# A change to a kernel

A Trainium2 kernel in Tile for eight cores. Each change is traced through the code before it is run; then its result is given, and at the end why.

## The inputs

From the reference program:

~~~python
D_MODEL = 1024
BATCH = 1
SEQ = 2048
DEPTH = 1
CHUNK = 64
Q_BLOCK = 128
EPS = 1e-6
FOX_HEADS = 8
FOX_HD = 64
FOX_W = FOX_HEADS * FOX_HD
MLA_HEADS = 8
MLA_NOPE = 64
MLA_ROPE = 32
MLA_V = 64
Q_LORA = 256
KV_LORA = 128
ROPE_THETA = 10000.0
MLA_W = MLA_HEADS * MLA_V
MIX_W = FOX_W + MLA_W
IN_SIZES = (FOX_W, FOX_W, FOX_W, FOX_HEADS, Q_LORA, KV_LORA, MLA_ROPE)
IN_COLS = int(sum(IN_SIZES))
IN_SPLITS = [int(s) for s in np.cumsum(IN_SIZES)[:-1]]
D_FF = 4 * D_MODEL
kernel_name = "hymba_fox_mla_sqrelu_block"
_drawn_inputs = setup_float32
def setup_float32(seed: int = 0) -> dict:
    key = jax.random.key(0)
    ks = jax.random.split(key, 16)
    L = DEPTH
    def w(k, shape, fan_in):
        return jax.random.normal(k, shape, jnp.float32) * fan_in ** -0.5
    def gain(k, shape):
        return 1.0 + 0.05 * jax.random.normal(k, shape, jnp.float32)
    return {
        "x": jax.random.normal(ks[0], (BATCH, SEQ, D_MODEL), jnp.float32),
        "g_mix": gain(ks[1], (L, D_MODEL)),
        "w_in": w(ks[2], (L, D_MODEL, IN_COLS), D_MODEL),
        "b_f": 3.0 + 0.5 * jax.random.normal(ks[3], (L, FOX_HEADS), jnp.float32),
        "g_q": gain(ks[4], (L, Q_LORA)),
        "w_q_up": w(ks[5], (L, Q_LORA, MLA_HEADS * (MLA_NOPE + MLA_ROPE)), Q_LORA),
        "g_kv": gain(ks[6], (L, KV_LORA)),
        "w_kv_up": w(ks[7], (L, KV_LORA, MLA_HEADS * (MLA_NOPE + MLA_V)), KV_LORA),
        "w_o": w(ks[8], (L, MIX_W, D_MODEL), MIX_W),
        "g_mlp": gain(ks[9], (L, D_MODEL)),
        "w_ff1": w(ks[10], (L, D_MODEL, D_FF), D_MODEL),
        "w_ff2": w(ks[11], (L, D_FF, D_MODEL), D_FF),
        "g_final": gain(ks[12], (D_MODEL,)),
    }
def setup_float32(seed=0):
    import zlib
    import numpy as np
    out = dict(_drawn_inputs(seed))
    spreads = {}
    factors = {'g_mix': 2.825, 'g_q': 8.0, 'g_kv': 8.0, 'g_mlp': 4.827}
    for name, (base, spread) in spreads.items():
        noise = np.random.default_rng([zlib.crc32(name.encode()), seed]).standard_normal(out[name].shape)
        drawn = base * np.exp(spread * noise) if base else spread * noise
        out[name] = __import__('jax').numpy.asarray(drawn.astype(out[name].dtype))
    for name, factor in factors.items():
        out[name] = (out[name] * factor).astype(out[name].dtype)
    return out
def setup_inputs():
    return {k: jnp.asarray(v).astype(jnp.bfloat16) for k, v in setup_float32(0).items()}
~~~

## The kernel

This version passes the check below.

~~~python
from contextlib import ExitStack
import numpy as np
import concourse.bass as bass
from concourse import mybir
from concourse.replica_groups import get_cc_xor_peer_info
F32 = mybir.dt.float32
F16 = mybir.dt.float16
BF = mybir.dt.bfloat16
ALU = mybir.AluOpType
ACT = mybir.ActivationFunctionType
AX = mybir.AxisListType
SAFE = 1e-30
GROUPS = [list(range(8))]
def input_shard_spec():
    return {}
def _consts():
    pos = np.arange(2048, dtype=np.float32)
    inv = (np.float32(10000.0) ** (-np.arange(16, dtype=np.float32) / np.float32(16))).astype(np.float32)
    ang = (pos[:, None] * inv[None, :]).astype(np.float32)
    cos, sin = np.cos(ang).astype(np.float32), np.sin(ang).astype(np.float32)
    c32 = np.concatenate([cos, cos], axis=1).T
    s32 = np.concatenate([sin, sin], axis=1).T
    csT = np.stack([np.tile(c32, (4, 1)), np.tile(s32, (4, 1))], axis=1).reshape(128, 4096)
    csR = np.concatenate([cos, cos, -sin, sin], axis=1).copy()
    ident = np.eye(128, dtype=np.float32)
    q = np.arange(128)[:, None]
    k = np.arange(128)[None, :]
    mf = np.where(k > q, -1e30, 0.0).astype(np.float32)
    mm = np.where((k // 64) > (q // 64), -1e30, 0.0).astype(np.float32)
    big = np.concatenate([ident, mf, mm], axis=1)
    a = np.arange(16) % 2 * 8 + np.arange(16) // 2
    U = (a[:, None] < a[None, :]).astype(np.float32)
    augf = np.zeros((33, 8, 2, 2, 128), np.float32)
    augf[0, :, 0], augf[1, :, 0] = -64.0, -1.0
    augf[2, :, 1], augf[3, :, 1] = 64.0, 1.0
    augf[32, :, 1] = -1.0
    augm = np.zeros((2, 8, 2, 2, 128), np.float32)
    augm[0, :, 1] = -1.0
    augm[1, :, 0, :, 0:64] = 1.0
    augm[1, :, 1, :, 64:128] = -60000.0
    augf, augm = (a.transpose(0, 2, 1, 3, 4) for a in (augf, augm))
    return csT, csR, big, U, augf.reshape(33, 4096), augm.reshape(2, 4096)
def kernel(tc, ins, outs):
    nc = tc.nc
    out = outs[0]
    csT, csR, big_np, U_np, augf_np, augm_np = _consts()
    with ExitStack() as es:
        def sb(name, bufs=1, **kw):
            return es.enter_context(tc.sbuf_pool(name=name, bufs=bufs, **kw))
        main = sb("main")
        qkp = tc.sbuf_pool(name="qk", bufs=1, side="right")
        qk = qkp.__enter__()
        ps = {
            n: es.enter_context(tc.psum_pool(name=f"ps_{n}", bufs=k)) for n, k in (("s", 2), ("g", 2), ("a", 2), ("m", 1), ("f", 1))
        }
        PE, POOL, DVE, ACTE = (getattr(mybir.EngineType, n) for n in ("PE", "Pool", "DVE", "Activation"))
        def pt(n, shape=(128, 512), dt=F32):
            return ps[n].tile(list(shape), dt, name=n)
        turn = [0]
        def pany():
            turn[0] += 1
            return pt("sga"[turn[0] % 3])
        qkf = qk.tile([128, 2, 8, 2, 128], F16, name="QKF")
        qkm = qk.tile([128, 2, 8, 2, 128], F16, name="QKM")
        QKF, QKM = (a[:].rearrange("p w r t i -> p r w t i") for a in (qkf, qkm))
        VALL = qk.tile([128, 8, 2, 2, 65], F16, name="VALL")
        FALL = main.tile([16, 128], F32, name="FALL")
        OTA = main.tile([128, 8, 128], F16, name="OTA")
        OTB = main.tile([128, 8, 128], F16, name="OTB")
        OT = [OTA, OTB]
        YA = nc.dram_tensor("ya", [8, 128, 1024], BF)
        ccs = ExitStack()
        cc = ccs.enter_context(
            tc.collective(
                replica_groups=GROUPS,
                sems=9,
                shared_outs=[qkf[0:64], qkm[0:96], VALL[:], FALL[:], OTA[:], OTB[:], YA[:, :, :]],
            )
        )
        def after(ins, dep):
            if dep is not None:
                tc.add_manual_dep(
                    ins.ins, dep.ins.name,
                    mybir.DependencyInfo(mybir.DependencyClass.Sync, mybir.DependencyReason.DATA), reason="paced load",
                )
        d_big = nc.inline_tensor(big_np.astype(mybir.dt.np(BF)), name="cbig")
        d_U = nc.inline_tensor(U_np, name="cU")
        d_csT = nc.inline_tensor(csT, name="ccsT")
        d_csR = nc.inline_tensor(csR, name="ccsR")
        d_augf = nc.inline_tensor(augf_np.astype(np.float16), name="caugf")
        d_augm = nc.inline_tensor(augm_np.astype(np.float16), name="caugm")
        p1 = tc.sbuf_pool(name="p1", bufs=1, side="right")
        p1c = p1.__enter__()
        bigc = main.tile([128, 384], BF, name="bigc")
        win = p1c.tile([128, 8, 1960], BF, name="win")
        win_d = ins["w_in"][0].rearrange("(k p) c -> p k c", p=128)
        xs = [main.tile([128, 1024], BF, name=f"x{t}") for t in range(2)]
        gall = p1c.tile([19, 128], BF, name="gall")
        warm = p1c.tile([128, 512], BF, name="warm")
        nc.vector.memset(warm[:], 0.0)
        nc.vector.memset(qkf[96:128], 0.0)
        nc.vector.memset(qkm[96:128], 0.0)
        pid = nc.scalar.partition_id()
        for t in range(2):
            nc.scalar.dma_start(out=xs[t][:], in_=ins["x"][0, bass.ds(pid * 128 + t * 1024, 128), :])
        nc.sync.dma_start(out=bigc[:], in_=d_big[:, :])
        nc.sync.dma_start(out=gall[0:8], in_=ins["g_mix"][0].rearrange("(k p) -> k p", p=128))
        nc.sync.dma_start(out=gall[8:10], in_=ins["g_q"][0].rearrange("(k p) -> k p", p=128))
        nc.sync.dma_start(out=gall[10:11], in_=ins["g_kv"][0].rearrange("(k p) -> k p", p=128))
        nc.sync.dma_start(out=gall[11:19], in_=ins["g_mlp"][0].rearrange("(k p) -> k p", p=128))
        nc.sync.dma_start(out=win[:, :, 1536:1960], in_=win_d[:, :, 1536:1960])
        csr = p1c.tile([128, 2, 64], F32, name="csr")
        cst = p1c.tile([128, 2, 2, 128], F32, name="cst")
        bf_ = main.tile([8, 1], F32, name="bf")
        bfh = main.tile([8, 1], BF, name="bfh")
        U = p1c.tile([16, 16], F32, name="U")
        gfin = main.tile([128, 1024], BF, name="gfin")
        pid_g = nc.gpsimd.partition_id()
        nc.gpsimd.dma_start(out=csr[:], in_=d_csR[:, :].rearrange("(t r) c -> r t c", t=2)[bass.ds(pid_g * 128, 128), :, :])
        nc.sync.dma_start(out=bfh[:], in_=ins["b_f"][0].rearrange("(k p) -> k p", p=1))
        for lo in (0, 256, 512, 768):
            nc.sync.dma_start(out=win[:, :, lo:lo + 256], in_=win_d[:, :, lo:lo + 256])
        nc.gpsimd.dma_start(
            out=cst[:].rearrange("p w t i -> p (w t) i"),
            in_=d_csT[:, :].rearrange("c (w r) -> c w r", w=4)[:, :, bass.ds(pid_g * 128, 128)],
        )
        wqr = p1c.tile([128, 2, 8, 96], BF, name="wqr")
        wkr = p1c.tile([128, 8, 2, 64], BF, name="wkr")
        wqn = p1c.tile([128, 2, 512], BF, name="wqn")
        wqp = p1c.tile([128, 2, 2, 256], BF, name="wqp")
        wkv = p1c.tile([128, 2, 8, 64], BF, name="wkv")
        nc.sync.dma_start(
            out=wqr[:].rearrange("p k h c -> p k (h c)"), in_=ins["w_q_up"][0].rearrange("(k p) c -> p k c", p=128)
        )
        nc.sync.dma_start(out=wkr[:].rearrange("p h w d -> p (h w d)"), in_=ins["w_kv_up"][0])
        nc.sync.dma_start(out=U[:], in_=d_U[:, :])
        nc.sync.dma_start(out=qkf[64:97].rearrange("p w r t i -> p (w r t i)"), in_=d_augf[:, :])
        for n, row in enumerate((96, 127)):
            nc.sync.dma_start(out=qkm[row:row + 1].rearrange("p w r t i -> p (w r t i)"), in_=d_augm[n:n + 1, :])
        nc.sync.dma_start(out=win[:, :, 1024:1536], in_=win_d[:, :, 1024:1536])
        idb = bigc[:, 0:128]
        maskf = bigc[:, 128:256]
        maskm = bigc[:, 256:384]
        id16 = main.tile([128, 128], F16, name="id16")
        gT = main.tile([128, 19], F32, name="gT")
        gm, glat, gml = gT[:, 0:8], gT[:, 8:11], gT[:, 11:19]
        mhalf = main.tile([128, 2], F32, name="mhalf")
        one = main.tile([128, 1], F16, name="one")
        ones16 = p1c.tile([16, 128], F32, name="ones16")
        sV = p1c.tile([128, 8, 2, 2, 65], F16, name="sV")
        wA = sb("wA")
        wo = wA.tile([128, 8, 1024], BF, name="wo")
        W1 = [wA.tile([128, 8, 1024], BF, name=f"W1_{c}") for c in range(3)]
        junk = p1c.tile([128, 1024], BF, name="junk")
        def rms(ss, n):
            r = main.tile([128, n], F32, name="rstd", bufs=4)
            nc.gpsimd.tensor_scalar(out=r[:], in0=ss[:], scalar1=1e-6, scalar2=None, op0=ALU.add)
            nc.gpsimd.tensor_tensor(out=r[:], in0=r[:], in1=mhalf[:, 0:n], op=ALU.pow)
            return r
        front = ExitStack()
        front.enter_context(tc.manual_schedule(engines={PE, POOL, DVE, ACTE}))
        wp = pt("a")
        for i in range(10):
            nc.tensor.matmul(wp[:], warm[:, 0:128], warm[:], start=True, stop=True)
        nc.gpsimd.memset(mhalf[:], -0.5)
        nc.gpsimd.memset(ones16[:], 1.0)
        nc.gpsimd.memset(one[:], 1.0)
        nc.gpsimd.memset(sV[:, :, :, :, 64:65], 1.0)
        nc.vector.tensor_copy(id16[:], idb)
        nc.scalar.preload_act_table_set("natural_log_exp_and_others")
        hT = p1c.tile([128, 8, 2, 128], F16, name="hT")
        gp = pt("m", (128, 19), BF)
        nc.tensor.transpose(gp[:], gall[:], bigc[0:19, 0:19])
        for i in range(2):
            nc.tensor.matmul(wp[:], warm[:, 0:128], warm[:], start=True, stop=True)
        for t in range(2):
            ss = main.tile([128, 1], F32, name="ss", bufs=4)
            nc.scalar.activation(junk[:], xs[t][:], ACT.Square, scale=1.0 / 32, accum_out=ss[:])
            r = rms(ss, 1)
            dr = p1c.tile([128, 128], F16, name="dr", bufs=2)
            nc.vector.tensor_scalar(out=dr[:], in0=idb, scalar1=r[:, 0:1], scalar2=None, op0=ALU.mult)
            if t == 0:
                nc.vector.tensor_copy(gT[:], gp[:])
            for e in range(2):
                tp = pt("sg"[e], (128, 4, 128))
                for k in range(4):
                    nc.tensor.matmul(
                        tp[:, k, :], xs[t][:, (e * 4 + k) * 128:(e * 4 + k + 1) * 128], dr[:], start=True, stop=True
                    )
                nc.vector.tensor_tensor(
                    out=hT[:, e * 4:e * 4 + 4, t, :], in0=tp[:],
                    in1=gm[:, e * 4:e * 4 + 4].unsqueeze(2).to_broadcast([128, 4, 128]), op=ALU.mult,
                )
        def hTk(k):
            return hT[:, k].rearrange("p t i -> p (t i)")
        latT = p1c.tile([128, 3, 2, 128], F16, name="latT")
        krT = p1c.tile([128, 2, 128], F16, name="krT")
        z = p1c.tile([8, 256], F32, name="z")
        lns = []
        def latents(t):
            pl = pt("a")
            for k in range(8):
                nc.tensor.matmul(pl[:, 0:424], hT[:, k, t, :], win[:, k, 1536:1960], start=(k == 0), stop=(k == 7))
            ss = main.tile([128, 2], F32, name="ss2", bufs=2)
            nc.scalar.activation(junk[:, 0:256], pl[:, 8:264], ACT.Square, scale=1.0 / 16, accum_out=ss[:, 0:1])
            nc.scalar.activation(
                junk[:, 256:384], pl[:, 264:392], ACT.Square, scale=float(128 ** -0.5), accum_out=ss[:, 1:2]
            )
            r = rms(ss, 2)
            ln = p1c.tile([128, 424], F16, name="ln", bufs=2)
            t1 = p1c.tile([128, 32], F32, name="t1", bufs=2)
            t2 = p1c.tile([128, 32], F32, name="t2", bufs=2)
            nc.vector.tensor_copy(ln[:, 416:424], pl[:, 0:8])
            nc.vector.tensor_tensor(out=t1[:], in0=pl[:, 392:424], in1=csr[:, t, 0:32], op=ALU.mult)
            nc.vector.tensor_tensor(out=t2[:, 0:16], in0=pl[:, 408:424], in1=csr[:, t, 32:48], op=ALU.mult)
            nc.vector.tensor_tensor(out=t2[:, 16:32], in0=pl[:, 392:408], in1=csr[:, t, 48:64], op=ALU.mult)
            nc.vector.tensor_tensor(out=ln[:, 384:416], in0=t1[:], in1=t2[:], op=ALU.add)
            nc.vector.tensor_scalar(out=ln[:, 0:256], in0=pl[:, 8:264], scalar1=r[:, 0:1], scalar2=None, op0=ALU.mult)
            nc.vector.tensor_scalar(out=ln[:, 256:384], in0=pl[:, 264:392], scalar1=r[:, 1:2], scalar2=None, op0=ALU.mult)
            lns.append(ln)
        def latents_T(t):
            ln = lns[t]
            tp = pt("f", (128, 4, 128), F16)
            nc.tensor.transpose(tp[0:40, 3, :], ln[:, 384:424], id16[:])
            for k in range(3):
                nc.tensor.transpose(tp[:, k, :], ln[:, k * 128:(k + 1) * 128], id16[:])
            nc.vector.tensor_scalar(
                out=z[:, t * 128:(t + 1) * 128], in0=tp[32:40, 3, :], scalar1=bf_[:, 0:1], scalar2=None, op0=ALU.add
            )
            nc.vector.tensor_copy(krT[64:96, t, :], tp[0:32, 3, :])
            nc.vector.tensor_tensor(
                out=latT[:, :, t, :], in0=tp[:, 0:3, :], in1=glat.unsqueeze(2).to_broadcast([128, 3, 128]), op=ALU.mult
            )
        def latk(k):
            return latT[:, k].rearrange("p t i -> p (t i)")
        sF = p1c.tile([64, 8, 512], F16, name="sF")
        def foxqk(w, cp):
            pq = pany()
            for j in range(2):
                lo = w * 512 + (cp * 2 + j) * 128
                for k in range(8):
                    nc.tensor.matmul(
                        pq[:, j * 256:(j + 1) * 256], win[:, k, lo:lo + 128], hTk(k), start=(k == 0), stop=(k == 7)
                    )
            pv = pq[:].rearrange("p (j f) -> p j f", j=2)
            dst = sF[:, cp * 4:cp * 4 + 4, w * 256:(w + 1) * 256].rearrange("p (j e) f -> p j e f", e=2)
            nc.scalar.copy(dst[:, :, 0, :], pv[0:64])
            nc.vector.tensor_copy(dst[:, :, 1, :], pv[64:128])
        def send_qk(dst, rows, src, w, sem):
            inc = cc.remote_dma_broadcast_einops(
                dst[0:rows, w].rearrange("p r t i -> p r (t i)"), src[0:rows, :, w * 256:(w + 1) * 256],
                remote_sem=cc.sems[sem], rearrange="R p S f -> S p R f",
            )
            cc.wait_inc(cc.sems[sem], inc, acquire=[dst[0:rows, w]])
        def tok(b):
            return b % 8, b // 8
        SC = (0.125, float(96 ** -0.5))
        order = [(hd, b) for hd in range(2) for b in range(8)]
        order += [(0, 8), (0, 9), (1, 8), (0, 10), (1, 9), (0, 11), (1, 10), (0, 12), (1, 11), (0, 13), (1, 12), (0, 14),
                  (0, 15), (1, 13), (1, 14), (1, 15)]
        m16s, mxs, PTs, avs, o_sb = {}, {}, {}, {}, {}
        def s_unit(i, c, redo=False):
            hd, b = order[i]
            QK = QKF if hd == 0 else QKM
            K = 128 if hd == 0 else 127
            R, t = tok(b)
            q = QK[0:K, R, 0, t, :]
            nch = b // 4 + 1
            if c == 0:
                m16s[i] = main.tile([128, 1], F16, name="m16r" if redo else "m16", bufs=2 if redo else 8)
                if nch > 1:
                    mxs[i] = main.tile([128, 4], F32, name="mxr" if redo else "mx", bufs=2 if redo else 8)
            n = min(4, b + 1 - c * 4)
            Rc, tc_ = tok(c * 4)
            s = pt("s")
            last = c == nch - 1
            if hd == 0:
                nc.tensor.matmul(
                    s[:, 0:n * 128], q, QK[0:K, Rc:Rc + n, 1, tc_, :], start=True, stop=not last, skip_group_check=True
                )
                if last:
                    nc.tensor.matmul(
                        s[:, (n - 1) * 128:n * 128], idb, maskf, start=False, stop=True, skip_group_check=True
                    )
            else:
                m = n - 1 if last else n
                if m:
                    nc.tensor.matmul(s[:, 0:m * 128], q, QK[0:K, Rc:Rc + m, 1, tc_, :], start=True, stop=True)
                if last:
                    nc.tensor.matmul(
                        s[:, m * 128:n * 128], QK[:, R, 0, t, :], QK[:, R, 1, t, :], start=True, stop=True
                    )
            dst = m16s[i][:, 0:1] if nch == 1 else mxs[i][:, c:c + 1]
            nc.vector.tensor_reduce(out=dst, in_=s[:, 0:n * 128], axis=AX.X, op=ALU.max)
            if last and nch > 1:
                nc.vector.tensor_reduce(out=m16s[i][:, 0:1], in_=mxs[i][:, 0:nch], axis=AX.X, op=ALU.max)
        near = {}
        def near_scores(b0):
            m = near[b0] = main.tile([128, 4], F16, name="near", bufs=2)
            for e in range(2):
                s = pt("s")
                for j in range(2):
                    b = b0 + e * 2 + j
                    R, t = tok(b)
                    q = QKF[:, R, 0, t, :]
                    Rp, tp = tok(max(b - 1, 0))
                    for n, (Rk, tk, diag) in enumerate(((Rp, tp, b == 0), (R, t, True))):
                        o = s[:, j * 256 + n * 128:j * 256 + n * 128 + 128]
                        nc.tensor.matmul(o, q, QKF[:, Rk, 1, tk, :], start=True, stop=not diag, skip_group_check=True)
                        if diag:
                            nc.tensor.matmul(o, idb, maskf, start=False, stop=True, skip_group_check=True)
                nc.vector.tensor_reduce(
                    out=m[:, e * 2:e * 2 + 2], in_=s[:].rearrange("p (j k) -> p j k", j=2), axis=AX.X, op=ALU.max
                )
        def near_rows(b0):
            R0, t = tok(b0)
            tp = pt("m", (1, 4, 128), F16)
            for j in range(4):
                nc.tensor.transpose(tp[:, j, :], near[b0][:, j:j + 1], id16[:])
            nc.vector.tensor_copy(QKF[96:97, R0:R0 + 4, 0, t, :], tp[:])
        units = [(i, g) for i, (hd, b) in enumerate(order) for g in range(b // 4 + 1)]
        first = {}
        for u, (i, g) in enumerate(units):
            first.setdefault(i, u)
        latents(0)
        latents(1)
        nc.vector.tensor_copy(bf_[:], bfh[:])
        foxqk(0, 0)
        latents_T(0)
        for k in range(2):
            pr = wqp[:, k].rearrange("p w (h c) -> p w h c", c=32)
            nc.vector.tensor_copy(pr[:, 0], wqr[:, k, :, 64:96])
            nc.vector.tensor_scalar(
                out=pr[:, 1, :, 0:16], in0=wqr[:, k, :, 80:96], scalar1=-1.0, scalar2=None, op0=ALU.mult
            )
            nc.vector.tensor_copy(pr[:, 1, :, 16:32], wqr[:, k, :, 64:80])
        foxqk(0, 1)
        latents_T(1)
        az = p1c.tile([8, 256], F32, name="az")
        lf = p1c.tile([8, 256], F32, name="lf")
        nc.vector.scalar_tensor_tensor(out=az[:], in0=z[:], scalar=-1.0, in1=z[:], op0=ALU.mult, op1=ALU.max)
        nc.scalar.activation(az[:], az[:], ACT.Exp, scale=-1.0)
        nc.scalar.activation(az[:], az[:], ACT.Ln, bias=1.0)
        nc.vector.scalar_tensor_tensor(out=lf[:], in0=z[:], scalar=0.0, in1=az[:], op0=ALU.min, op1=ALU.subtract)
        nc.gpsimd.tensor_copy(wkv[:, 1], wkr[:, :, 1])
        for k in range(2):
            nc.gpsimd.tensor_copy(wqn[:, k].rearrange("p (h c) -> p h c", c=64), wqr[:, k, :, 0:64])
        nc.gpsimd.tensor_copy(wkv[:, 0], wkr[:, :, 0])
        inc = cc.remote_dma_broadcast_einops(
            FALL[:], lf[:], remote_sem=cc.sems[0], rearrange="R S (t i) -> S (R t) i", sizes={"t": 2}
        )
        cc.wait_inc(cc.sems[0], inc, acquire=[FALL[:]])
        sM = p1c.tile([128, 8, 512], F16, name="sM")
        nc.gpsimd.tensor_copy(
            sM[64:96, :, 256:512], krT[64:96].rearrange("p t i -> p (t i)").unsqueeze(1).to_broadcast([32, 8, 256])
        )
        send_qk(qkf, 64, sF, 0, 1)
        foxqk(1, 0)
        foxqk(1, 1)
        send_qk(qkf, 64, sF, 1, 7)
        cs = p1c.tile([16, 128], F32, name="cs")
        def cum():
            nc.vector.tensor_tensor_scan(
                out=cs[:], data0=ones16[:], data1=FALL[:], initial=0.0, op0=ALU.mult, op1=ALU.add
            )
        def forget_rows():
            po = pt("m", (128, 1))
            nc.tensor.matmul(po[0:16, :], U[:], cs[:, 127:128], start=True, stop=True)
            off = main.tile([16, 1], F32, name="off")
            nc.vector.tensor_copy(off[:], po[0:16, :])
            nc.vector.tensor_scalar(out=cs[:], in0=cs[:], scalar1=off[:, 0:1], scalar2=8.0, op0=ALU.add, op1=ALU.mult)
            cp_ = p1c.tile([64, 128], F16, name="cp")
            nc.vector.tensor_scalar(out=cp_[0:16], in0=cs[:], scalar1=1.0 / 64, scalar2=None, op0=ALU.mult)
            nc.vector.scalar_tensor_tensor(
                out=cp_[32:48], in0=cp_[0:16], scalar=-64.0, in1=cs[:], op0=ALU.mult, op1=ALU.add
            )
            for row, side, w, q in ((64, 1, 0, nc.sync), (66, 0, 0, nc.scalar), (65, 1, 1, nc.sync), (67, 0, 1, nc.scalar)):
                q.dma_start(
                    out=qkf[row:row + 1, side].rearrange("p r t i -> p (r t) i"), in_=cp_[w * 32:w * 32 + 16, :]
                )
        def rope_mm(c):
            pq = pany()
            for w in range(2):
                for k in range(2):
                    nc.tensor.matmul(
                        pq[:, w * 256:(w + 1) * 256], wqp[:, k, w, c * 128:(c + 1) * 128], latk(k),
                        start=(k == 0), stop=(k == 1),
                    )
            return pq
        def rope_out(c, pq):
            tab = p1c.tile([128, 2, 256], F32, name="tab", bufs=2)
            nc.vector.tensor_tensor(
                out=tab[:], in0=pq[:].rearrange("p (w f) -> p w f", w=2), in1=cst[:].rearrange("p w t i -> p w (t i)"),
                op=ALU.mult,
            )
            qr = p1c.tile([128, 256], F16, name="qr", bufs=2)
            nc.vector.tensor_tensor(out=qr[:], in0=tab[:, 0], in1=tab[:, 1], op=ALU.add)
            for j in range(4):
                nc.vector.tensor_copy(sM[64:96, c * 4 + j, 0:256], qr[j * 32:(j + 1) * 32])
        def nope_mm(src, cp):
            pk = pany()
            for j in range(2):
                c = cp * 2 + j
                o = pk[:, j * 256:(j + 1) * 256]
                if src == 0:
                    for k in range(2):
                        nc.tensor.matmul(o, wqn[:, k, c * 128:(c + 1) * 128], latk(k), start=(k == 0), stop=(k == 1))
                else:
                    wk = wkv[:, 0, c * 2:c * 2 + 2].rearrange("p h d -> p (h d)")
                    nc.tensor.matmul(o, wk, latk(2), start=True, stop=True)
            return pk
        def nope_out(src, cp, pk):
            pv = pk[:].rearrange("p (j f) -> p j f", j=2)
            dst = sM[0:64, cp * 4:cp * 4 + 4, src * 256:(src + 1) * 256].rearrange("p (j e) f -> p j e f", e=2)
            nc.scalar.copy(dst[:, :, 0, :], pv[0:64])
            if src == 0:
                nc.scalar.copy(dst[:, :, 1, :], pv[64:128])
            else:
                nc.vector.tensor_copy(dst[:, :, 1, :], pv[64:128])
        def v_fox(t):
            pv = pany()
            for k in range(8):
                nc.tensor.matmul(pv[:], hT[:, k, t, :], win[:, k, 1024:1536], start=(k == 0), stop=(k == 7))
            nc.scalar.copy(sV[:, :, 0, t, 0:64], pv[:].rearrange("p (h d) -> p h d", d=64))
        def v_mla(t):
            pv = pany()
            nc.tensor.matmul(pv[:], latT[:, 2, t, :], wkv[:, 1].rearrange("p h d -> p (h d)"), start=True, stop=True)
            nc.scalar.copy(sV[:, :, 1, t, 0:64], pv[:].rearrange("p (h d) -> p h d", d=64))
        v_fox(0)
        cum()
        v_mla(0)
        forget_rows()
        pr = [rope_mm(c) for c in range(2)]
        rope_out(0, pr[0])
        v_fox(1)
        v_mla(1)
        inc = cc.remote_dma_broadcast_einops(
            VALL[:].rearrange("p r w t i -> p r (w t i)"),
            sV[:].rearrange("p r w t i -> p r (w t i)"),
            remote_sem=cc.sems[3],
            rearrange="R p S f -> S p R f",
        )
        cc.wait_inc(cc.sems[3], inc, acquire=[VALL[:]])
        rope_out(1, pr[1])
        pq = [nope_mm(0, c) for c in range(2)]
        for c in range(2):
            nope_out(0, c, pq[c])
        send_qk(qkm, 96, sM, 0, 2)
        near_scores(0)
        pk = [nope_mm(1, c) for c in range(2)]
        near_rows(0)
        for c in range(2):
            nope_out(1, c, pk[c])
        send_qk(qkm, 96, sM, 1, 8)
        front.close()
        p1.__exit__(None, None, None)
        wB = sb("wB", reuse_waits="tile")
        W1.append(wB.tile([128, 8, 1024], BF, name="W1_3"))
        W2 = [wB.tile([128, 8, 1024], BF, name=f"W2_{c}") for c in range(3)]
        gate = main.tile([1, 8], F16, name="gate")
        paced = [nc.gpsimd.tensor_copy(gate[:], qkm[0:1, 1, 0, 0, 0:8])] * 3
        def load(o, i):
            dma = nc.sync.dma_start(out=o, in_=i)
            after(dma, paced[-3])
            paced.append(dma)
        wo_d = ins["w_o"][0].rearrange("(a r d) c -> a d r c", a=2, d=64)
        w1_d = ins["w_ff1"][0].rearrange("(k p) f -> p k f", p=128)
        w2_d = ins["w_ff2"][0].rearrange("(k p) c -> p k c", p=128)
        for a in range(2):
            for r in range(0, 8, 4):
                load(wo[a * 64:(a + 1) * 64, r:r + 4], wo_d[a, :, r:r + 4])
        for c in range(4):
            for k in range(0, 8, 2):
                load(W1[c][:, k:k + 2], w1_d[:, k:k + 2, c * 1024:(c + 1) * 1024])
        for c in range(3):
            for k in range(0, 8, 2):
                load(W2[c][:, k:k + 2], w2_d[:, c * 8 + k:c * 8 + k + 2, :])
        load(gfin[:], ins["g_final"][:].partition_broadcast(128))
        att = sb("att", reuse_waits="tile")
        sO = [att.tile([128, 8, 128], F16, name=f"sO{t}") for t in range(2)]
        recs = att.tile([128, 2, 16], F32, name="recs")
        nsafe = att.tile([1, 3], mybir.dt.int32, name="nsafe")
        h2T = [att.tile([128, 8, 128], F16, name=f"h2T{t}") for t in range(2)]
        jk = att.tile([128, 1024], BF, name="jk")
        x1 = [att.tile([128, 1024], F32, name=f"x1_{t}") for t in range(2)]
        def m_unit(i):
            hd, b = order[i]
            R, t = tok(b)
            tp = pt("m", (1, 128), F16)
            nc.tensor.transpose(tp[:], m16s[i][:], id16[:])
            nc.scalar.copy((QKF if hd == 0 else QKM)[96:97, R, 0, t, :], tp[:])
        def g_unit(i, g):
            hd, b = order[i]
            QK = QKF if hd == 0 else QKM
            R, t = tok(b)
            K = 128 if hd == 0 else 127
            q = QK[0:K, R, 0, t, :]
            n = min(4, b + 1 - g * 4)
            big = pt("g")
            for j in range(n):
                kb = g * 4 + j
                Rj, tj = tok(kb)
                o = big[:, j * 128:(j + 1) * 128]
                diag = kb == b
                if diag and hd == 1:
                    nc.tensor.matmul(o, QK[:, R, 1, t, :], QK[:, R, 0, t, :], start=True, stop=True)
                else:
                    nc.tensor.matmul(o, QK[0:K, Rj, 1, tj, :], q, start=True, stop=not diag)
                    if diag:
                        nc.tensor.matmul(o, maskf, idb, start=False, stop=True)
            PT = PTs[i, g] = qk.tile([128, 512], BF, name="PT", bufs=6)
            nc.scalar.activation(PT[:, 0:n * 128], big[:, 0:n * 128], ACT.Exp, scale=SC[hd])
        def a_unit(i, g):
            hd, b = order[i]
            R, t = tok(b)
            n = min(4, b + 1 - g * 4)
            j0, b0 = b % 4, b - b % 4
            if g == 0 and j0 == 0:
                avs[hd, b0] = pt("a", (128, 4, 65))
            av = avs[hd, b0]
            PT = PTs.pop((i, g))
            for j in range(n):
                kb = g * 4 + j
                Rj, tj = tok(kb)
                nc.tensor.matmul(
                    av[:, j0, :], PT[:, j * 128:(j + 1) * 128], VALL[:, Rj, hd, tj, :], start=(kb == 0), stop=(kb == b),
                    skip_group_check=True,
                )
            if b == b0 + 3 and g == b // 4:
                a_out(hd, b0, av)
        def a_out(hd, b0, av):
            rec = recs[:, hd, b0:b0 + 4]
            nc.vector.reciprocal(rec, av[:, :, 64])
            if b0 not in o_sb:
                o_sb[b0] = att.tile([128, 4, 128], F16, name="o", bufs=3)
            nc.vector.tensor_tensor(
                out=o_sb[b0][:, :, hd * 64:(hd + 1) * 64], in0=av[:, :, 0:64],
                in1=rec.unsqueeze(2).to_broadcast([128, 4, 64]), op=ALU.mult,
            )
        spans = ((0, 8), (8, 12), (12, 16))
        oks = {}
        def check(n):
            b0, b1 = spans[n]
            low = att.tile([128, 1], F32, name="low", bufs=2)
            oks[n] = att.tile([128, 1], F16, name="ok", bufs=2)
            nc.vector.tensor_reduce(out=low[:], in_=recs[:, 0, b0:b1], axis=AX.X, op=ALU.min)
            nc.vector.tensor_scalar(out=oks[n][:], in0=low[:], scalar1=SAFE, scalar2=None, op0=ALU.is_ge)
        def count(n):
            p = pt("m", (1, 1))
            nc.tensor.matmul(p[:], oks[n][:], one[:], start=True, stop=True)
            nc.vector.tensor_copy(nsafe[:, n:n + 1], p[:])
        def guard(n):
            b0, b1 = spans[n]
            R0, t = tok(b0)
            v = nc.values_load(nsafe[0:1, n:n + 1], engines=[PE, ACTE, DVE])
            with tc.If(v < 128):
                nc.vector.memset(QKF[96:97, R0:R0 + b1 - b0, 0, t, :], 0.0)
                for c0 in range(b0, b1, 4):
                    redo(c0)
        def redo(b0):
            R0, t = tok(b0)
            for b in range(b0, b0 + 4):
                i = order.index((0, b))
                for c in range(b // 4 + 1):
                    s_unit(i, c, True)
                m_unit(i)
            av = pt("f", (128, 4, 65))
            for kb in range(b0 + 4):
                Rk, tk = tok(kb)
                j0 = max(0, kb - b0)
                big = pt("s")
                nc.tensor.matmul(
                    big[:, j0 * 128:512], QKF[:, Rk, 1, tk, :], QKF[:, R0 + j0:R0 + 4, 0, t, :], start=True,
                    stop=kb < b0, skip_group_check=True,
                )
                if kb >= b0:
                    nc.tensor.matmul(
                        big[:, j0 * 128:(j0 + 1) * 128], maskf, idb, start=False, stop=True, skip_group_check=True
                    )
                nc.scalar.activation(jk[:, j0 * 128:512], big[:, j0 * 128:512], ACT.Exp, scale=SC[0])
                for j in range(j0, 4):
                    nc.tensor.matmul(
                        av[:, j, :], jk[:, j * 128:(j + 1) * 128], VALL[:, Rk, 0, tk, :], start=kb == 0, stop=kb == b0 + j,
                        skip_group_check=True,
                    )
            a_out(0, b0, av)
        def o_unit(b0):
            tp = pt("f", (128, 4, 128), F16)
            for j in range(4):
                nc.tensor.transpose(tp[:, j, :], o_sb[b0][:, j, :], id16[:])
            R, t = tok(b0)
            nc.vector.tensor_copy(sO[t][:, R:R + 4, :], tp[:])
        u2 = att.tile([128, 32, 128], BF, name="u2")
        def exchange_o(t):
            inc = cc.remote_dma_broadcast_einops(
                OT[t][:], sO[t][:], remote_sem=cc.sems[4 + t], rearrange="R p S f -> S p R f"
            )
            cc.wait_inc(cc.sems[4 + t], inc, acquire=[OT[t][:]])
        def proj_o(t, c):
            p = pt("s" if t else "f")
            for r in range(8):
                nc.tensor.matmul(p[:], OT[t][:, r, :], wo[:, r, c * 512:(c + 1) * 512], start=(r == 0), stop=(r == 7))
            nc.vector.tensor_tensor(
                out=x1[t][:, c * 512:(c + 1) * 512], in0=p[:], in1=xs[t][:, c * 512:(c + 1) * 512], op=ALU.add
            )
            if c == 0:
                return
            ss = main.tile([128, 1], F32, name="ss", bufs=4)
            nc.scalar.activation(jk[:], x1[t][:], ACT.Square, scale=1.0 / 32, accum_out=ss[:])
            r = rms(ss, 1)
            h2[t] = att.tile([128, 1024], F16, name="h2", bufs=1)
            nc.vector.tensor_scalar(out=h2[t][:], in0=x1[t][:], scalar1=r[:, 0:1], scalar2=None, op0=ALU.mult)
        h2 = {}
        def h2_T(t):
            tp = pt("f", (128, 8, 128), F16)
            for k in range(8):
                nc.tensor.transpose(tp[:, k, :], h2[t][:, k * 128:(k + 1) * 128], id16[:])
            nc.vector.tensor_tensor(
                out=h2T[t][:], in0=tp[:], in1=gml.unsqueeze(2).to_broadcast([128, 8, 128]), op=ALU.mult
            )
        def ff1(t, f0, n, p):
            for j in range(n):
                f = f0 + j
                for k in range(8):
                    nc.tensor.matmul(
                        p[:, j * 128:(j + 1) * 128], W1[f // 8][:, k, (f % 8) * 128:(f % 8 + 1) * 128], h2T[t][:, k, :],
                        start=(k == 0), stop=(k == 7),
                    )
            r = att.tile([128, 512], F16, name="r", bufs=2)
            if t == 0 and f0 % 4 == 0:
                nc.vector.tensor_scalar(
                    out=r[:, 0:n * 128], in0=p[:, 0:n * 128], scalar1=0.0, scalar2=None, op0=ALU.max
                )
            else:
                nc.scalar.activation(r[:, 0:n * 128], p[:, 0:n * 128], ACT.Relu)
            nc.gpsimd.tensor_tensor(
                out=u2[:, f0:f0 + n, :].rearrange("p a b -> p (a b)"), in0=r[:, 0:n * 128], in1=r[:, 0:n * 128],
                op=ALU.mult,
            )
        def ff2_new(t):
            return dict(ss=main.tile([128, 4], F32, name="ssf", bufs=2), xg=att.tile([128, 1024], F32, name="xg"), n=0)
        def ff2(p, lo, w, f0=0, f1=32):
            for f in range(f0, f1):
                nc.tensor.matmul(
                    p[:, 0:w], u2[:, f, :], W2[f // 8][:, f % 8, lo:lo + w], start=(f == 0), stop=(f == 31),
                    skip_group_check=True,
                )
        def ff2_out(t, p, lo, w, st):
            xc = x1[t][:, lo:lo + w]
            nc.vector.tensor_tensor(out=xc, in0=p[:, 0:w], in1=xc, op=ALU.add)
            n = st["n"]
            nc.scalar.activation(jk[:, 0:w], xc, ACT.Square, scale=1.0 / 32, accum_out=st["ss"][:, n:n + 1])
            st["n"] = n + 1
            if lo + w < 1024:
                nc.vector.tensor_tensor(out=st["xg"][:, lo:lo + w], in0=xc, in1=gfin[:, lo:lo + w], op=ALU.mult)
            else:
                st["last"] = lo
        def finish(t, st):
            ss = main.tile([128, 1], F32, name="ss", bufs=4)
            nc.vector.tensor_reduce(out=ss[:], in_=st["ss"][:, 0:st["n"]], axis=AX.X, op=ALU.add)
            r = rms(ss, 1)
            y = att.tile([128, 1024], BF, name="y", bufs=1)
            lo = st["last"]
            nc.scalar.mul(y[:, 0:256], st["xg"][:, 0:256], r[:, 0:1])
            nc.vector.tensor_scalar(
                out=y[:, 256:lo], in0=st["xg"][:, 256:lo], scalar1=r[:, 0:1], scalar2=None, op0=ALU.mult
            )
            nc.vector.scalar_tensor_tensor(
                out=y[:, lo:], in0=x1[t][:, lo:], scalar=r[:, 0:1], in1=gfin[:, lo:], op0=ALU.mult, op1=ALU.mult
            )
            rows = out[0, t * 1024:(t + 1) * 1024, :].rearrange("(r p) f -> p r f", p=128)
            if t == 0:
                inc = cc.remote_dma_broadcast_einops(
                    YA[:, :, :].rearrange("r p f -> p r f"), y[:], remote_sem=cc.sems[6], repeat="R p f -> S p R f"
                )
                cc.wait_inc(cc.sems[6], inc, acquire=[YA[:, :, :]])
                nc.sync.dma_start(out=rows.rearrange("p r f -> r p f"), in_=YA[:, :, :])
                return
            nc.sync.dma_start(out=rows[:, 0, :], in_=y[:])
            got = W1[0]
            near, far = range(1, 4), range(4, 8)
            for arm in tc.SwitchCoreId([POOL]):
                rank = arm.logical % 8
                routes = {
                    r: get_cc_xor_peer_info(arm.logical - rank + r, r, node_id_4=arm.node_id_4) for r in range(1, 8)
                }
                if rank:
                    to = routes[rank]
                    c2.remote_dma(
                        got[:, rank, :], y[:], remote_sem=c2.sems[0 if rank in near else 1], pid=to.peer_pid,
                        routing_id=to.peer_routing_id, dma_engine_mask=to.peer_dma_mask,
                    )
                else:
                    c2.wait_entry_barrier(synchronizes=[got[:]])
                    for n, rs in enumerate((near, far)):
                        c2.wait_inc(
                            c2.sems[n], sum(bin(routes[r].peer_dma_mask).count("1") for r in rs),
                            acquire=[got[:, rs[0]:rs[-1] + 1, :]],
                        )
            for rs in (near, far):
                nc.sync.dma_start(out=rows[:, rs[0]:rs[-1] + 1, :], in_=got[:, rs[0]:rs[-1] + 1, :])
        back = ExitStack()
        back.enter_context(tc.manual_schedule(engines={PE}))
        LEAD, MLEAD, LAG = 7, 2, 2
        fill = {}
        def at(u, what):
            fill.setdefault(u, []).append(what)
        def send_a():
            o_unit(0)
            o_unit(4)
            exchange_o(0)
        def done(hd, b):
            i = order.index((hd, b))
            return first[i] + b // 4 + LAG
        su = [u for u in range(len(units)) if order[units[u][0]][0]]
        mi = [i for i in range(len(order)) if order[i][0]]
        for b0 in (4, 8, 12):
            u = first[order.index((0, b0))]
            at(max(0, u - 5), lambda b0=b0: near_scores(b0))
            at(max(1, u - 3), lambda b0=b0: near_rows(b0))
        for n, (b0, b1) in enumerate(spans):
            u = done(0, b1 - 1)
            at(u, lambda n=n: check(n))
            at(u + 3, lambda n=n: count(n))
            at(u + 7, lambda n=n: guard(n))
        u = done(1, 7)
        at(u + 1, send_a)
        at(u + 10, lambda: proj_o(0, 0))
        at(u + 12, lambda: proj_o(0, 1))
        at(u + 18, lambda: h2_T(0))
        for n in range(16):
            at(u + 20 + 2 * n, lambda n=n: ff1(0, 2 * n, 2, pt("f")))
        at(done(1, 11) + 2, lambda: o_unit(8))
        for u in range(len(units) + LAG):
            while su and su[0] <= u + LEAD:
                s_unit(*units[su.pop(0)])
            while mi and first[mi[0]] <= u + MLEAD:
                m_unit(mi.pop(0))
            if u < len(units):
                g_unit(*units[u])
            if u >= LAG:
                a_unit(*units[u - LAG])
            for what in fill.pop(u, ()):
                what()
        o_unit(12)
        exchange_o(1)
        qkp.__exit__(None, None, None)
        late = sb("late", side="right", reuse_waits="tile")
        W2.append(late.tile([128, 8, 1024], BF, name="W2_3"))
        for k in range(0, 8, 2):
            load(W2[3][:, k:k + 2], w2_d[:, 24 + k:24 + k + 2, :])
        for u in sorted(fill):
            for what in fill[u]:
                what()
        st0 = ff2_new(0)
        pa, pb = pt("g"), pt("a")
        ff2(pa, 0, 512, 0, 24)
        proj_o(1, 0)
        proj_o(1, 1)
        ff2(pb, 512, 512, 0, 24)
        h2_T(1)
        ff2(pa, 0, 512, 24, 32)
        ff2_out(0, pa, 0, 512, st0)
        ff2(pb, 512, 512, 24, 32)
        ff2_out(0, pb, 512, 512, st0)
        finish(0, st0)
        for f0 in range(0, 32, 4):
            ff1(1, f0, 4, pany())
        ccs.close()
        with tc.collective(replica_groups=GROUPS, sems=2, shared_outs=[W1[0][:]]) as c2:
            st1 = ff2_new(1)
            for lo, w in ((0, 512), (512, 256), (768, 256)):
                p = pany()
                ff2(p, lo, w)
                ff2_out(1, p, lo, w, st1)
            finish(1, st1)
        back.close()
~~~

## The check

Each version is built for the chip and then run in the instruction-level simulator with its race detector on. The run must end, and the outputs must be finite and agree with the reference within bounds. A version can fail by a data race, a semaphore race, a deadlock, NaN or inf, wrong values, a read of memory that it has not written, or a refusal by the build. The simulator fills memory that was never written with NaN and refuses most reads of bytes that still belong to an earlier tile. Tile gives a tile its slot at its first write; tiles of one tag take their slots in the order in which the code first writes them, while other ready work may be reordered; a deadlock over slots is found when the kernel is built.

## Change 1, to the kernel above

~~~diff
--- before.py
+++ after.py
@@ -171,9 +171,9 @@
         hT = p1c.tile([128, 8, 2, 128], F16, name="hT")
         gp = pt("m", (128, 19), BF)
         nc.tensor.transpose(gp[:], gall[:], bigc[0:19, 0:19])
-        for i in range(2):
-            nc.tensor.matmul(wp[:], warm[:, 0:128], warm[:], start=True, stop=True)
         for t in range(2):
+            for i in range((5, 6)[t]):
+                nc.tensor.matmul(wp[:], warm[:, 0:128], warm[:], start=True, stop=True)
             ss = main.tile([128, 1], F32, name="ss", bufs=4)
             nc.scalar.activation(junk[:], xs[t][:], ACT.Square, scale=1.0 / 32, accum_out=ss[:])
             r = rms(ss, 1)
@@ -295,10 +295,10 @@
             if last and nch > 1:
                 nc.vector.tensor_reduce(out=m16s[i][:, 0:1], in_=mxs[i][:, 0:nch], axis=AX.X, op=ALU.max)
         near = {}
-        def near_scores(b0):
-            m = near[b0] = main.tile([128, 4], F16, name="near", bufs=2)
+        def near_mm(b0, pool="s"):
+            ts = []
             for e in range(2):
-                s = pt("s")
+                s = pt(pool)
                 for j in range(2):
                     b = b0 + e * 2 + j
                     R, t = tok(b)
@@ -309,9 +309,16 @@
                         nc.tensor.matmul(o, q, QKF[:, Rk, 1, tk, :], start=True, stop=not diag, skip_group_check=True)
                         if diag:
                             nc.tensor.matmul(o, idb, maskf, start=False, stop=True, skip_group_check=True)
+                ts.append(s)
+            return ts
+        def near_max(b0, ts):
+            m = near[b0] = main.tile([128, 4], F16, name="near", bufs=2)
+            for e, s in enumerate(ts):
                 nc.vector.tensor_reduce(
                     out=m[:, e * 2:e * 2 + 2], in_=s[:].rearrange("p (j k) -> p j k", j=2), axis=AX.X, op=ALU.max
                 )
+        def near_scores(b0):
+            near_max(b0, near_mm(b0))
         def near_rows(b0):
             R0, t = tok(b0)
             tp = pt("m", (1, 4, 128), F16)
@@ -446,9 +453,12 @@
         for c in range(2):
             nope_out(0, c, pq[c])
         send_qk(qkm, 96, sM, 0, 2)
-        near_scores(0)
         pk = [nope_mm(1, c) for c in range(2)]
+        n0 = near_mm(0)
+        near_max(0, n0)
+        n4 = near_mm(4, "a")
         near_rows(0)
+        near_max(4, n4)
         for c in range(2):
             nope_out(1, c, pk[c])
         send_qk(qkm, 96, sM, 1, 8)
@@ -714,7 +724,8 @@
             return first[i] + b // 4 + LAG
         su = [u for u in range(len(units)) if order[units[u][0]][0]]
         mi = [i for i in range(len(order)) if order[i][0]]
-        for b0 in (4, 8, 12):
+        at(1, lambda: near_rows(4))
+        for b0 in (8, 12):
             u = first[order.index((0, b0))]
             at(max(0, u - 5), lambda b0=b0: near_scores(b0))
             at(max(1, u - 3), lambda b0=b0: near_rows(b0))
@@ -728,8 +739,9 @@
         at(u + 10, lambda: proj_o(0, 0))
         at(u + 12, lambda: proj_o(0, 1))
         at(u + 18, lambda: h2_T(0))
+        late_ff = (len(units) - 1, len(units), len(units) + 1)
         for n in range(16):
-            at(u + 20 + 2 * n, lambda n=n: ff1(0, 2 * n, 2, pt("f")))
+            at(u + 20 + 2 * n if n < 13 else late_ff[n - 13], lambda n=n: ff1(0, 2 * n, 2, pt("f")))
         at(done(1, 11) + 2, lambda: o_unit(8))
         for u in range(len(units) + LAG):
             while su and su[0] <= u + LEAD:
@@ -769,7 +781,7 @@
         ccs.close()
         with tc.collective(replica_groups=GROUPS, sems=2, shared_outs=[W1[0][:]]) as c2:
             st1 = ff2_new(1)
-            for lo, w in ((0, 512), (512, 256), (768, 256)):
+            for lo, w in ((0, 512), (512, 384), (896, 128)):
                 p = pany()
                 ff2(p, lo, w)
                 ff2_out(1, p, lo, w, st1)
~~~

### Trace

1. The hunks in order.
 - Warm matmuls: 2 become 5 before t=0 and 6 before t=1, all into `wp` (tag "a").
 - `near_scores` is split into `near_mm` (PE, with a pool argument) and `near_max` (DVE).
 - Front end: `near_mm(0)` moves after `pk`. `near_mm(4, "a")`, `near_rows(0)` and `near_max(4, n4)` then come before `nope_out(1, c, ...)`.
 - Back end: block 4 loses its scheduled scores, and `near_rows(4)` is placed at unit 1.
 - The last three `ff1(0, ...)` calls move to `late_ff`.
 - The final ff2 widths become 512, 384, 128.

2. Warm matmuls. `wp` is the first tile of tag "a" (2 slots), and `gp` sits in "m". Nobody reads `wp`, and every write has `start=True`. The next "a" tile, `latents(0)`, takes the other slot. `latents(1)` takes `wp`'s slot after its last matmul, which is earlier on PE. `warm` is memset in full before. Nothing is lost here.

3. Which slots do the front-end tiles hold? `pany()` increments `turn` and then picks `"sga"[turn % 3]`. By hand:
 - foxqk(0,0) 1=g, foxqk(0,1) 2=a, foxqk(1,0) 3=s, foxqk(1,1) 4=g.
 - v_fox(0) 5=a, v_mla(0) 6=s, rope_mm(0) 7=g, rope_mm(1) 8=a.
 - v_fox(1) 9=s, v_mla(1) 10=g.
 - nope_mm(0,0) 11=a, nope_mm(0,1) 12=s, nope_mm(1,0) 13=g, nope_mm(1,1) 14=a.

 So `pk[0]` is in "g" and `pk[1]` is in "a". Direct `pt(...)` calls do not move `turn`.

4. `near_mm(0)` takes two "s" tiles. The last earlier "s" tiles are v_fox(1), read by an ACT copy, and `pq[1]`, read by `nope_out(0, 1, ...)`, which for `src == 0` uses two ACT copies. These come before the new code and depend on nothing in it. Both slots come free, and `near_max(0, n0)` can run.

5. `near_mm(4, "a")` takes two "a" tiles, both written before either is read. Tag "a" has 2 banks (`("a", 2)`); each [128,512] F32 tile is 2 KiB, one bank.
 - The two latest holders are `pq[0]` (turn 11) and `pk[1]` (turn 14).
 - e=0 takes the slot of `pq[0]`, whose readers in `nope_out(0, 0, ...)` are earlier ACT copies. That is available.
 - e=1 must take the slot of e=0, once `near_max(4)` has read it, or the slot of `pk[1]`. Are all of its readers able to finish first?

6. The readers of `pk[1]` are in `nope_out(1, 1, pk[1])`: `nc.scalar.copy(dst[:, :, 0, :], pv[0:64])` on ACT and, since `src` is 1, `nc.vector.tensor_copy(dst[:, :, 1, :], pv[64:128])` on DVE. The slot is released only after both.

 The code writes that DVE copy after `near_max(4, n4)`. The DVE order from `pk` on is: near_max(0) two reductions; near_rows(0) copy; near_max(4) e=0; near_max(4) e=1; nope_out(1,0) copy; nope_out(1,1) copy.

7. Can DVE run the copy of `pk[1]` ahead of the reductions? The front is under `tc.manual_schedule(engines={PE, POOL, DVE, ACTE})`, closed by `front.close()` after the last `send_qk`. DVE is named in it, so its instructions keep the order in which they are written. VectorE's queue is also strict FIFO by the Trainium skill's page on PSUM, so a waiting instruction is not overtaken at run time.

8. The ring, then:
 - PE: e=1 matmuls of `near_mm(4, "a")` need a slot of tag "a", so they wait for the DVE copy in `nope_out(1, 1)`, which frees that of `pk[1]`, or for `near_max(4)` e=0, which frees that of the e=0 tile.
 - DVE: that copy stands behind `near_max(4)` e=1, which reads the e=1 tile that PE has not written.

 PE also holds `near_rows(0)`'s transposes behind the e=1 matmuls. DVE would therefore already stop at near_rows(0)'s copy from "m", ahead of near_max(4). So neither `near_max(4)` e=0 nor the copy of `pk[1]` is ever reached. In the earlier order `near_scores(0)` used "s" alone, and `near_rows(0)` needed no "a" bank, so no such ring existed. Could another "a" bank help? All eight are spoken for: 2+2+2+1+1.

9. `near_rows(4)` at unit 1: `near` has 2 buffers, holding blocks 0 and 4. Block 8 takes block 0's buffer, already transposed; block 12 takes block 4's after unit 1. The row 96 values for ranks 4..7 are first needed by `g_unit` of b=4 at unit 4, so the write is in time. The score queries `near_mm(4)` reads (R=4..7, side 0) do not overlap `near_rows(0)`'s ranks 0..3.

10. `late_ff`: units are 2·4·(1+2+3+4)=80, so the positions are 79, 80, 81, inside the loop of 82 trips. `done(1, 7)` is 22+1+2=25, so n=12 lands at 69. The u2 pieces 26..31 are still written before `ff2(pa, 0, 512, 0, 24)` is followed by f=24..31. No piece is read before it is made.

11. Widths 512, 384, 128: lo reaches 896 and 896+128=1024 sets `last`. `xg` is written on [0, 896), which covers `y[:, 256:lo]`. Three sums fit `ss` of 4 columns. Each width fits one bank. This change is sound.

12. The forecast: the deciding place is the second "a" tile of `near_mm(4, "a")`. The slots of tag "a" are held by the e=0 tile and `pk[1]`, whose DVE readers are ordered behind `near_rows(0)`'s copy, and that copy's transposes stand on PE behind the matmuls of that second tile. The cycle is certain on any schedule honouring the manual order, and it should be found over slots when the kernel is built. The other hunks show no fault.

Verdict before the run: it deadlocks (chance of passing: 4 in 100).

### Result

The version deadlocked.

~~~text
concourse.bass_interp.DeadlockException: Deadlock detected!
Tile a_545 (needed by I-546, InstMatmult from kernel.py::309) is waiting for a slot of tag 'a' (without tag= or offset=, a tile's tag is its name) of pool 'ps_a' (bufs=2); all of that tag's slots are held by a_517, a_538.
If the tiles on a line above must be live at the same time, raise bufs= for their tag or give some of them another tag.
Core 0, ins I-547, InstMatmult from kernel.py::309 deadlocked waiting for instruction I-546, InstMatmult from kernel.py::309 to start in instruction I-547
Core 0, ins I-548, InstMatmult from kernel.py::311 deadlocked waiting for instruction I-547, InstMatmult from kernel.py::309 to start in instruction I-548
Core 0, ins I-548, InstMatmult from kernel.py::311 deadlocked waiting for instruction I-546, InstMatmult from kernel.py::309 to start in instruction I-548
Core 0, ins I-549, InstMatmult from kernel.py::309 deadlocked waiting for instruction I-546, InstMatmult from kernel.py::309 to start in instruction I-549
Core 0, ins I-549, InstMatmult from kernel.py::309 deadlocked waiting for instruction I-548, InstMatmult from kernel.py::311 to start in instruction I-549
Core 0, ins I-550, InstMatmult from kernel.py::309 deadlocked waiting for instruction I-548, InstMatmult from kernel.py::311 to start in instruction I-550
Core 0, ins I-551, InstMatmult from kernel.py::311 deadlocked waiting for instruction I-546, InstMatmult from kernels/tile_own_d
~~~

## Trying a fix

Step 8 found this ring: a_545 is the e=1 tile of `near_mm(4, "a")`, I-546 its first matmul, a_538 the e=0 tile, a_517 `pk[1]`. The message is cut. Tag "s" supplies slots that the earlier `near_max(0, n0)` frees, without reordering anything.

~~~diff
--- before.py
+++ after.py
@@ -457,5 +457,5 @@
         n0 = near_mm(0)
         near_max(0, n0)
-        n4 = near_mm(4, "a")
+        n4 = near_mm(4)
         near_rows(0)
         near_max(4, n4)
~~~

Both "s" slots are released by the two reductions of `near_max(0, n0)`, which stand earlier on DVE and need only matmuls earlier on PE. `near_rows(0)` and `near_max(4, n4)` then follow, and the `pk` copies after them block nobody they wait for. PSUM stays at eight banks and two "near" buffers suffice. The remaining risk is a fault hidden in the back end, where `near_rows(4)` at unit 1 and the ff1 calls at 79 to 81 look sound. Chance of passing: 93 in 100.

The patched version passed the check.

The run confirms that the ring is gone and that the check finds no second fault behind it. The patched version was not run on a chip, and no hunk was tested alone. The patch cures the fault. It gives up the separate bank tag: `near_mm(4)` now waits for the reductions of `near_max(0, n0)`, and the `pool` argument is unused. By the same rule, moving the `nope_out(1, c, pk[c])` loop ahead of `near_rows(0)` should also break the ring and would keep tag "a"; that version was not run.

## Why change 1 failed

A tile gets its slot at its first write, and only after every reader of the slot's earlier holder. Under a `manual_schedule` that names both, PE and DVE keep the written order, so a first write on PE may not wait for a DVE reader that is written behind work needing that write or a later PE instruction. Here the DVE copy of `pk[1]` stands behind the copy in `near_rows(0)` and the reductions of `near_max(4, n4)`. That a tile gets its slot at its first write is given under "The check". The message confirms the slot that is waited for; its printed part does not show the DVE half of the ring, which is read from the code. Before the change `near_scores(0)` used "s", and no other "a" tile was wanted before `nope_out(1, 1, pk[1])`.

On a chip. The build stops while the instructions are being ordered, so no program exists and nothing reaches a chip.

The trace in hindsight. The forecast was right, and steps 5 to 8 decided it. The turns 1 to 14, the 80 units, `done(1, 7)` = 25 and the eight banks recount the same. The result settles the doubt in step 12 about where the cycle would be found. The remaining hunks, judged sound in steps 2 and 9 to 11, were not tested by the failing run. The patched version keeps them and passes, which supports those steps for all the hunks together and proves no one of them alone.

To carry over. When a tile is added under a manual schedule, list the holders of the slots of its tag that it may take, rotating ones included, and check that for at least one of them no read or write of it is ordered behind an instruction that waits, directly or through another engine's order, for the new tile's first write.
